# A change to a kernel

A Trainium2 kernel in Tile. Each change is traced through the code before it is run; then its result is given, and at the end why.

## The inputs

From the reference program:

~~~python
D_MODEL = 1024
BATCH = 1
SEQ = 256
DEPTH = 2
ROPE_THETA = 500000.0
EPS = 1e-6
NEG = -1e30
Q_BLOCK = 128
GROUP_WIDTH = D_MODEL // 4
D_MIX = 4 * GROUP_WIDTH
MLA_HEADS = 4
MLA_NOPE = 64
MLA_ROPE = 32
MLA_QK = MLA_NOPE + MLA_ROPE
MLA_V = GROUP_WIDTH // MLA_HEADS
MLA_Q_RANK = 256
MLA_KV_RANK = 128
CONV_WIDTH = 3
SG_CHUNK = 128
SG_GROUPS = 4
SG_GDIM = GROUP_WIDTH // SG_GROUPS
MOBA_HEADS = 4
MOBA_HD = GROUP_WIDTH // MOBA_HEADS
MOBA_ROT = MOBA_HD // 4
MOBA_BLOCK = 256
MOBA_TOPK = 3
SPLIT_SIZES = (
    MLA_Q_RANK, MLA_KV_RANK, MLA_ROPE, GROUP_WIDTH,
    GROUP_WIDTH, GROUP_WIDTH, GROUP_WIDTH, GROUP_WIDTH,
    GROUP_WIDTH, GROUP_WIDTH, GROUP_WIDTH,
    GROUP_WIDTH, GROUP_WIDTH, GROUP_WIDTH, GROUP_WIDTH,
)
D_IN = 3488
D_POOL = D_MODEL // 2
POOL_WINDOWS = (2, 4, 8, 16)
N_POOL_GROUPS = len(POOL_WINDOWS)
POOL_GROUP = D_POOL // N_POOL_GROUPS
D_ATTN = D_MODEL // 2
HEAD_DIM = 64
N_HEADS = D_ATTN // HEAD_DIM
D_IN_2 = D_POOL + 3 * D_ATTN
def setup_inputs(seed=0):
    out = dict(first_inputs(seed))
    for name, value in second_inputs(seed + 1).items():
        if name != "x":
            out[name + "_2"] = value
    return out
def setup_inputs(seed=0):
    import zlib
    import numpy as np
    out = dict(_drawn_inputs(seed))
    spreads = {}
    factors = {'mla_q_norm_g': 6.355,
     'mla_kv_norm_g': 3.014,
     'mla_q_g': 4.115,
     'mla_k_nope_g': 6.266,
     'mla_k_rope_g': 7.763,
     'sg_ln_b': 4.148,
     'moba_q_g': 5.501,
     'moba_k_g': 7.067}
    for name, (base, spread) in spreads.items():
        noise = np.random.default_rng([zlib.crc32(name.encode()), seed]).standard_normal(out[name].shape)
        drawn = base * np.exp(spread * noise) if base else spread * noise
        out[name] = __import__('jax').numpy.asarray(drawn.astype(out[name].dtype))
    for name, factor in factors.items():
        out[name] = (out[name] * factor).astype(out[name].dtype)
    return out
~~~

## The kernel

This version passes the check below. Parts that the changes do not touch are left out, as marked.

~~~python
import math
from contextlib import ExitStack
import numpy as np
import concourse.bass as bass
from concourse import mybir
F32 = mybir.dt.float32
F32R = mybir.dt.float32r
BF16 = mybir.dt.bfloat16
I32 = mybir.dt.int32
AF = mybir.ActivationFunctionType
ALU = mybir.AluOpType
AX = mybir.AxisListType
PSUM = bass.MemoryType.PSUM
P = 128
D = 1024
T = 256
NT = 2
KD = D // P
# ... lines 19 to 21 left out
F_EXP = 3584
# ... lines 23 to 33 left out
def _host_consts():
# ... lines 35 to 39 left out
    before = (row < col).astype(np.float32)
# ... lines 41 to 52 left out
    for g, w in enumerate(POOL_WINDOWS):
        t_in = np.arange(T)[:, None]
        t_out = np.arange(T)[None, :]
# ... lines 56 to 72 left out
def _laid_out(x):
    f = lambda name: np.asarray(x[name])
    cols = [f(n).reshape(-1, P) for n, _ in _GAINS]
    for l in range(2):
        cols += [f("mla_q_norm_g")[l].reshape(-1, P), f("mla_kv_norm_g")[l].reshape(-1, P), f("sg_b")[l]]
    rows = [np.concatenate([f(n)[l].reshape(-1) for n, _ in _ROWS]) for l in range(2)]
    return {
        "c_cols": np.ascontiguousarray(np.concatenate(cols).T),
        "c_rows": np.stack(rows),
        "c_xT": np.ascontiguousarray(f("x")[0].T),
# ... lines 83 to 87 left out
class _Weights:
    def __init__(self, model, plan, halves):
        self.m, self.nc = model, model.nc
        self.plan, self.halves = plan, halves
        self.rings, self.spare = [], []
        self.loaded = self.taken = self.freed = self.reached = 0
        self.raw, self.split, self.whole, self.rest = {}, {}, set(), []
        self.at, self.piece = 0, 0
        self.pieces = self.fine = 4
        self.allow = math.inf
    def add_ring(self, pool, bufs, first=None, between=None):
        self.rings.append([pool, bufs, bufs])
        self.load(first, between)
    def load(self, most=None, between=None):
        while self.loaded < len(self.plan) and most != 0:
            most = most and most - 1
            ring = next((r for r in self.rings if r[2]), None)
            if ring is None and not self.spare:
                return
            src = self.plan[self.loaded]
            a, b = src.shape[1], src.shape[2]
            if ring:
                t = ring[0].tile([P, 2048], F32, name="raw", tag="raw", bufs=ring[1])
                ring[2] -= 1
                halves = [t[:, : a * b // 2], t[:, a * b // 2 : a * b]]
# ... lines 113 to 127 stand in the diff
    def _room(self):
# ... lines 129 to 135 stand in the diff
        if part == 0:
            self.split[key] = tuple(
                self.m.split_pool.tile([P, 1024], F32R, name=x, tag=x, bufs=self.halves) for x in ("whi", "wlo"))
        hi, lo = self.split[key]
        w = a * b // self.pieces
        c = slice(part * w, (part + 1) * w)
        src = halves[i // per][:, c]
        self.nc.scalar.activation(hi[:, c], src, AF.Copy)
        self.rest.append((key, part == per - 1, i == self.pieces - 1, hi[:, c], lo[:, c], src, self.m.weave.clock["scalar"]))
        self.piece += 1
        if self.piece == self.pieces:
            self.at, self.piece = j + 1, 0
    def _low(self):
        key, half, tile, hi, lo, src, _ = self.rest.pop(0)
        self.allow -= 1
        self.nc.vector.tensor_sub(lo, src, hi.bitcast(F32))
        if half:
            _, a, b, _, _ = self.raw[key[0]]
            self.split[key] = tuple(v[:, : a * b // 2].rearrange("p (a b) -> p a b", b=b) for v in self.split[key])
            self.whole.add(key)
        if tile:
            ring = self.raw.pop(key[0])[3]
            if ring:
                ring[2] += 1
                self.load()
    def tick(self):
# ... lines 162 to 168 stand in the diff
        while self.rest and self.allow > 0:
            key, when = self.rest[0][0], self.rest[0][-1]
            if 2 * key[0] + key[1] >= self.reached + AHEAD and (
                    clock["vector"] > t + 0.4 or when > max(t, clock["vector"]) + 0.4):
                break
            self._low()
        weave.now = before
    def take(self, n=1):
        def tile(j0, a):
            def row(j):
                key = (j0, 2 * j // a)
                self.reached = max(self.reached, 2 * j0 + key[1])
                while key not in self.whole:
                    if self.rest:
                        self._low()
                    else:
                        assert self._room()
                        self._high()
                return [v[:, j % (a // 2), :] for v in self.split[key]]
            return row
        out = [tile(self.taken + i, self.plan[self.taken + i].shape[1]) for i in range(n)]
        self.taken += n
        return out
    def lend(self, *halves):
        self.spare.append(halves)
        self.load()
    def slot(self):
        ring = self.rings[-1]
        assert self.loaded == len(self.plan) and ring[2]
        ring[2] -= 1
        return ring[0].tile([P, 2048], F32, name="raw", tag="raw", bufs=ring[1])
    def free(self):
        key = (self.freed // 2, self.freed % 2)
        del self.split[key]
        self.freed += 1
def _ap3(w, k0, nk, c0, c1):
    return w[k0 * P : (k0 + nk) * P, c0:c1].rearrange("(k p) c -> p k c", p=P)
class _Event:
    def __init__(self, weave):
        self.weave = weave
        self.done, self.time = False, 0.0
    def set(self):
        self.done, self.time = True, self.weave.now.ready
class _Task:
    def __init__(self, gen, ready):
        self.gen, self.ready, self.wake = gen, ready, ready
        self.event = None
class _Use:
    def __init__(self, free):
        self.free = self.last = free
        self.parts = []
class _Weave:
    LAT = 0.2
    def __init__(self):
        self.clock = dict.fromkeys(("tensor", "vector", "scalar", "gpsimd", "dma"), 0.0)
        self.uses, self.rings = {}, {}
        self.bulk = self.now = _Task(None, 0.0)
        self.tasks = []
        self.idle = lambda: None
    @property
    def t(self):
        return self.clock["tensor"]
    @t.setter
    def t(self, v):
        self.clock["tensor"] = v
    def event(self):
        return _Event(self)
    def use(self, ap):
        tile = ap.tensor
        use = self.uses.get(tile.name)
        if use is None:
            ring = self.rings.setdefault(tile.tag, [])
            n = tile.tag_meta.bufs
            use = self.uses[tile.name] = _Use(ring[-n].last if len(ring) >= n else 0.0)
            ring.append(use)
# ... lines 244 to 258 left out
    def begin(self, engine, outs, ins):
# ... lines 260 to 265 left out
        return max([start] + [self.use(ap).free + self.LAT for ap in outs])
    def end(self, engine, outs, ins, time):
        for ap in ins:
            use = self.use(ap)
            use.last = max(use.last, time)
        for ap in outs:
            use = self.use(ap)
            use.last = max(use.last, time)
            for lo, hi in self.spans(ap):
                use.parts = [p for p in use.parts if p[0] < lo or p[1] > hi] + [(lo, hi, time, engine)]
        self.now.before, self.now.ready = self.now.ready, time
    def note(self, engine, cost, outs, ins):
        time = max(self.clock[engine], self.begin(engine, outs, ins)) + cost
        self.clock[engine] = time
        self.end(engine, outs, ins, time)
    def aside(self):
        self.now.ready = self.now.before
    def spawn(self, gen, delay=0.0):
        self.tasks.append(_Task(gen, self.now.ready + delay))
    def spawn_for(self, ap, gen):
        self.tasks.append(_Task(gen, self.begin(None, [], [ap])))
    def _first(self):
        for s in self.tasks:
            if s.event is not None and s.event.done:
                s.wake = s.ready = max(s.ready, s.event.time)
                s.event = None
        return min((s for s in self.tasks if s.event is None), key=lambda s: s.wake, default=None)
    def _step(self, s):
        self.now = s
        try:
            r = next(s.gen)
            if isinstance(r, _Event):
                s.event = r
            else:
                s.wake = s.ready + (r or 0.0)
# ... lines 301 to 303 left out
    def _poll(self):
        while True:
            s = self._first()
            if s is None or s.wake > self.t:
# ... lines 308 to 312 left out
    def run(self, bulk):
        for item in bulk:
            if item is None:
                self._poll()
                continue
            while not item.done:
# ... lines 319 to 323 left out
        while self.tasks:
# ... lines 325 to 327 left out
class _Engine:
    def __init__(self, model, name, engine):
        self.model, self.name, self.engine = model, name, engine
        self.table = None
    def __getattr__(self, op):
        f = getattr(self.engine, op)
        def call(out, *args, **kw):
# ... lines 335 to 338 left out
            if op == "dma_start":
                start = max(weave.clock["dma"], weave.begin("dma", outs, ins) + 2.0, weave.t)
                weave.clock["dma"] = start + int(np.prod(out.shape)) / 90e3
                weave.end("dma", outs, ins, weave.clock["dma"])
# ... lines 343 to 359 left out
            self.table = f
        return 0.1 + n / 1220.0 + 0.19 * two + 1.3 * switch
class _Core:
    def __init__(self, model, nc):
        self.nc = nc
        for name in ("tensor", "vector", "scalar", "gpsimd", "sync"):
            setattr(self, name, _Engine(model, name, getattr(nc, name)))
# ... lines 367 to 374 stand in the diff
        self.const = pool("const")
        self.keep = pool("keep")
        self.small = pool("small")
        self.raw_pool = pool("rawp")
        self.split_pool = pool("splitp")
        self.psum = pool("psum", space=PSUM)
        self.raw_bufs = raw_bufs
        self.pairs = 0
        self.W = _Weights(self, self._plan(), SPLIT_HALVES)
        self.weave.idle = self.W.tick
        self.gbase, r = {}, 0
        for name, w in _GAINS:
            self.gbase[name] = r
            r += w
        for l in range(2):
            self.gbase["mla", l], self.gbase["sgb", l] = r, r + 3
            r += 7
        self.gcol = self.const.tile([P, a["c_cols"].shape[1]], F32, name="gcol")
        nc.scalar.dma_start(self.gcol, a["c_cols"])
        self.x = self.keep.tile([P, NT, D], F32, name="x")
        self.mats = self.const.tile([P, 3, P], F32, name="mats")
        self.ident, self.causal, self.upper = (self.mats[:, i, :] for i in range(3))
        self.mhalf = self.const.tile([P, 16], F32, name="mhalf")
        nc.gpsimd.memset(self.mhalf, -0.5)
        self.zeros = self.const.tile([P, 256], BF16, name="zeros")
        nc.vector.memset(self.zeros, 0.0)
        self.keep_warm(WARM[0])
        nc.scalar.activation(self.const.tile([P, 1], F32, name="table"), self.mhalf[:, :1], AF.Sin)
    def late_loads(self):
        nc, a = self.nc, self.a
        for tb in range(NT):
# ... lines 406 to 417 left out
    def _plan(self):
        a, plan = self.a, []
        for l in range(2):
            for _, c0, c1 in self.B1_CHUNKS:
                for k in (0, 4):
                    plan.append(_ap3(a["w_in"][l], k, 4, c0, c1))
            for g in self.B1_OUT:
                plan.append(_ap3(a["w_out"][l], 2 * g, 2, 0, D))
        for l in range(2):
            for _, c0, c1 in self.B2_CHUNKS:
                for k in (0, 4):
                    plan.append(_ap3(a["w_in_2"][l], k, 4, c0, c1))
            for g in self.B2_OUT:
                plan.append(_ap3(a["w_out_2"][l], 2 * g, 2, 0, D))
            if l == 0:
                for c0 in range(0, F_DENSE, 512):
                    n = min(512, F_DENSE - c0)
                    nk = 2048 // n
                    for w in (a["ffn_wg_2"][0], a["ffn_wu_2"][0]):
                        for k in range(0, KD, nk):
                            plan.append(_ap3(w, k, nk, c0, c0 + n))
                for k in range(0, F_DENSE // P, 2):
                    plan.append(_ap3(a["ffn_wd_2"][0], k, 2, 0, D))
            else:
                for e in range(N_EXP):
                    for c in range(F_EXP // 512 + 1):
                        if c < F_EXP // 512:
                            for k in (0, 4):
                                plan.append(_ap3(a["moe_wg_2"][0, e], k, 4, c * 512, c * 512 + 512))
                                plan.append(_ap3(a["moe_wu_2"][0, e], k, 4, c * 512, c * 512 + 512))
                        if c:
                            for k in (4 * c - 4, 4 * c - 2):
                                plan.append(_ap3(a["moe_wd_2"][0, e], k, 2, 0, D))
                n = 6 * (F_EXP // 512)
                base = len(plan) - N_EXP * n
                for e in range(N_EXP - 1):
                    j = base + (e + 1) * n
                    plan[j - 2 : j + 4] = plan[j : j + 4] + plan[j - 2 : j]
        return plan
    def mm(self, name="mm"):
        return self.psum.tile([P, 512], F32, name=name, tag="mm", bufs=4)
    def at(self, name="at"):
        return self.psum.tile([P, 512], F32, name=name, tag="at", bufs=2)
    def tr(self, name="tr"):
        return self.psum.tile([P, 512], F32, name=name, tag="tr", bufs=2)
    def st(self, shape, name="st"):
        n = int(np.prod(shape[1:]))
        t = self.small.tile([P, 16], F32, name=name, tag="st", bufs=48)
        v = t[:, :n]
        if len(shape) == 3:
            v = v.rearrange("p (a b) -> p a b", b=shape[2])
        return v
    def rstd(self, ms, shape, name="rstd"):
        nc = self.nc
        v = self.st(shape, name + "v")
        nc.gpsimd.tensor_scalar(v, ms, EPS, None, op0=ALU.add)
        r = self.st(shape, name)
        e = self.mhalf[:, : int(np.prod(shape[1:]))]
        if len(shape) == 3:
            e = e.rearrange("p (a b) -> p a b", b=shape[2])
        nc.gpsimd.tensor_tensor(r, v, e, op=ALU.pow)
        return r
    def sumsq(self, src, out, scale):
        j = self.small.tile([P, D], BF16, name="junk", tag="gT", bufs=2)
        self.nc.scalar.activation(j[:, : src.shape[-1]], src, AF.Square, scale=scale, accum_out=out)
    def _rope_tables(self):
# ... lines 484 to 493 left out
        nc.vector.tensor_scalar(kk, ang, 1.0 / (2.0 * math.pi), magic, op0=ALU.mult, op1=ALU.add)
        nc.vector.tensor_scalar(kk, kk, -magic, None, op0=ALU.add)
        yield None
        rest = 2.0 * math.pi
        for bits in (8, 9, 9, None):
            if bits is None:
# ... lines 500 to 504 left out
            nc.vector.scalar_tensor_tensor(ang, kk, -piece, ang, op0=ALU.mult, op1=ALU.add)
# ... lines 506 to 511 left out
        nc.vector.tensor_scalar(ang, ang, -1.0, math.pi / 2, op0=ALU.mult, op1=ALU.add)
# ... lines 513 to 516 left out
        for half, o in ((16, 0), (8, 16)):
            cc = c.tile([P, NT, 2 * half], F32, name=f"cc{half}")
            ss = c.tile([P, NT, 2 * half], F32, name=f"ss{half}")
            for j in range(2):
                nc.vector.tensor_copy(cc[:, :, j * half : (j + 1) * half], cos[:, :, o : o + half])
            nc.vector.tensor_scalar(ss[:, :, :half], sin[:, :, o : o + half], -1.0, None, op0=ALU.mult)
            nc.vector.tensor_copy(ss[:, :, half:], sin[:, :, o : o + half])
            self.rope[half] = (cc, ss)
    def apply_rope(self, v, half, nh, pool):
        nc = self.nc
        cc, ss = self.rope[half]
        s = [P, NT, nh, 2 * half]
        sh = [P, NT, nh, half]
# ... lines 530 to 532 left out
        nc.vector.tensor_tensor(w[:, :, :, :half], v[:, :, :, half:], _bc(ss[:, :, None, :half], sh), op=ALU.mult)
        nc.vector.tensor_tensor(w[:, :, :, half:], v[:, :, :, :half], _bc(ss[:, :, None, half:], sh), op=ALU.mult)
        nc.vector.tensor_tensor(v, u, w, op=ALU.add)
    def xT_pair(self, *names):
        tag = f"xT{self.pairs % 3}"
        self.pairs += 1
        return [self.keep.tile([P, 4, T], F32R, name=x, tag=tag, bufs=2) for x in names]
    def xT_tiles(self):
        pairs = [self.xT_pair("xTh", "xTl") for _ in range(2)]
        return [p[0] for p in pairs], [p[1] for p in pairs]
    def keep_warm(self, n):
        ps = self.mm("warm")
        for _ in range(n):
            self.nc.tensor.matmul(ps[:, :256], self.zeros[:, :P], self.zeros, start=True, stop=True)
    def transposes(self, srcs, rows=P):
        ps = self.tr()
# ... lines 549 to 551 left out
    def gain_T(self, src, g0, hi, lo, k0, tb):
# ... lines 553 to 558 left out
        nc.scalar.activation(h, t, AF.Copy)
        nc.vector.tensor_sub(w, t, h.bitcast(F32))
    def split_T(self, srcs, hi, lo):
# ... lines 562 to 564 left out
        nc.scalar.activation(hi, p3, AF.Copy)
        nc.vector.tensor_sub(lo, p3, hi.bitcast(F32))
    def mm3(self, ps, xh, xl, wh, wl, start, stop):
        nc = self.nc
        nc.tensor.matmul(ps, xh, wh, start=start, stop=False)
        nc.tensor.matmul(ps, xh, wl, start=False, stop=False)
        nc.tensor.matmul(ps, xl, wh, start=False, stop=stop)
# ... lines 572 to 574 left out
        n.ready = [[self.weave.event() for _ in range(2)] for _ in range(NT)]
# ... lines 576 to 579 left out
    def norm_scale(self, n, tb):
        ms = self.st([P, 1], "ms")
# ... lines 582 to 584 left out
    def add(self, tb, c, acc, scale=None):
# ... lines 586 to 591 left out
    def norm_side(self, n, tb, c, acc, scale=None):
# ... lines 593 to 603 left out
        W = self.W
# ... lines 605 to 608 left out
        for tb, i, j in order:
# ... lines 610 to 624 left out
    def out_proj(self, hi, lo, order, ready, done, ahead=None, free=None):
        W = self.W
        n = len(order)
        acc = [None] * NT
        for i in range(n - 1):
            last = i == n - 2
# ... lines 631 to 641 left out
            for tb in range(NT):
# ... lines 643 to 650 left out
                for s, j, c in units:
                    k = 2 * order[i + s] + j
                    wh, wl = rows[s](j)
                    cs = slice(c * 512, (c + 1) * 512)
                    end = last and (s, j) == kk[-1]
# ... lines 656 to 662 left out
    def attention(self, pool, name, qT, kT, v, v_ready, o, scale, diag, off, done=None):
        nc = self.nc
        S4 = [P, 4, P]
        for tb in range(NT):
# ... lines 667 to 687 left out
            for kb in range(tb + 1):
                for h in range(4):
                    nc.scalar.activation(ss[kb][:, h, :], ss[kb][:, h, :], AF.Exp, bias=nm[:, h : h + 1],
                                         scale=scale, accum_out=den[:, kb, h : h + 1])
# ... lines 692 to 721 left out
        for tb in range(NT):
# ... lines 723 to 753 left out
    def b1_layer(self, l, pool, n, nxt, aux):
        nc, weave = self.nc, self.weave
# ... lines 756 to 759 left out
        yh, yl = [None] * KD, [None] * KD
# ... lines 761 to 766 left out
        def mla():
            A = c["A"]
            ms = self.st([P, NT, 3], "ms3")
# ... lines 770 to 898 left out
        def conv():
# ... lines 900 to 910 left out
            ob.append(pool.tile(S3, F32, name="ob", tag="w1", bufs=1))
# ... lines 912 to 979 left out
    def first_norm(self, n, pool):
# ... lines 981 to 992 left out
        for i in range(4):
            for j in range(2):
# ... lines 995 to 997 left out
                nc.scalar.activation(h, xt[i][:, j, :], AF.Copy, scale=g)
                nc.vector.scalar_tensor_tensor(w, xt[i][:, j, :], g, h.bitcast(F32), op0=ALU.mult, op1=ALU.subtract)
            for _ in range(2):
                self.W._high()
                self.W._low()
        for r in n.ready:
            for e in r:
                e.set()
        return self.b1_aux(0, pool, nc.sync)
    def early(self, n):
        for tb in range(NT):
# ... lines 1009 to 1021 left out
    def b2_mixer(self, l, pool, n, nxt, ahead=None, last=None):
        nc, a, weave = self.nc, self.a, self.weave
# ... lines 1024 to 1030 left out
        got = {name: self.weave.event() for name, _, _ in self.B2_CHUNKS}
        pool_ready, out_ready = ([self.weave.event() for _ in range(NT)] for _ in range(2))
        added = [[self.weave.event() for _ in range(2)] for _ in range(NT)]
        pool_r, out_r = [None] * NT, [None] * NT
        att = [[self.weave.event() for _ in range(NT)] for _ in range(2)]
        yh, yl = [None] * KD, [None] * KD
        kp = pool.tile([P, 4, T], F32, name="kp")
        o = pool.tile([P, NT, 8, 64], F32, name="o")
        sl = lambda b: slice(b * P, (b + 1) * P)
        isq = 1.0 / math.sqrt(512.0)
        def q_side():
            yield None
            for tb in range(NT):
                p3 = self.transposes([c["q"][:, tb, sl(i)] for i in range(4)])
                for j in range(2):
                    r = slice(64 * j, 64 * j + 64)
                    nc.scalar.activation(qz[r, :, j, sl(tb)], p3[r], AF.Copy)
                yield None
        def k_side():
# ... lines 1050 to 1053 left out
            for g in range(2):
                weave.spawn(att_side(g), 1.0 * g)
# ... lines 1056 to 1061 left out
        def y_half(k0):
            h, w = self.xT_pair("yTh", "yTl")
            for j in range(4):
                yh[k0 + j], yl[k0 + j] = h[:, j, :], w[:, j, :]
            return h, w
        def pool_side():
            u = c["u"]
            yield None
            dT = pool.tile([P, 4, T], F32, name="dT")
            for g0 in (0, 2):
                ps = self.at()
                for j in range(2):
                    g = g0 + j
                    c0 = j * T
                    ug = lambda tb: u[:, tb, g * P : (g + 1) * P]
                    nc.tensor.matmul(ps[:, c0 : c0 + P], ug(0), pm[:, g, 0, :], start=True, stop=True)
                    nc.tensor.matmul(ps[:, c0 + P : c0 + T], ug(0), pm[:, g, 1, :], start=True, stop=False)
                    nc.tensor.matmul(ps[:, c0 + P : c0 + T], ug(1), pm[:, g, 2, :], start=False, stop=True)
                nc.vector.tensor_copy(dT[:, g0 : g0 + 2, :], ps.rearrange("p (g t) -> p g t", t=T))
# ... lines 1081 to 1083 left out
            for tb in range(NT):
                ps = self.at()
# ... lines 1086 to 1090 left out
                pool_ready[tb].set()
                pool_r[tb] = scale(z[:, tb, :])
        def scale(v):
            ms = self.st([P, 1], "ms")
            self.sumsq(v, ms, isq)
            return self.rstd(ms, [P, 1])
        def out_side():
            h, w = y_half(4)
            o3 = o.rearrange("p b h d -> p b (h d)")
            for tb in range(NT):
# ... lines 1101 to 1103 left out
                out_ready[tb].set()
                out_r[tb] = scale(o3[:, tb, :])
        def out_done(tb, c, acc):
            self.add(tb, c, acc, out_r[tb])
            added[tb][c].set()
        def pool_done(tb, c, acc):
            weave.spawn((last or self.norm_side)(nxt, tb, c, acc, pool_r[tb]))
            if last and tb == NT - 1:
                self.W.allow = 0
        starts = {"q": q_side, "k": k_side, "u": pool_side}
        slot = {"u": "c_q"}
        for i, (name, _, _) in enumerate(self.B2_CHUNKS):
            t = c[name] = pool.tile([P, NT, 512], F32, name="c_" + name, tag=slot.get(name, "c_" + name), bufs=1)
            def done(tb, ps, t=t):
                nc.scalar.activation(t[:, tb, :], ps, AF.Copy, scale=n.rs[tb])
            yield from self.proj(n, 512, done, first=i == 0)
            got[name].set()
            if name in starts:
                weave.spawn(starts[name]())
            if name == "v":
                weave.spawn(out_side())
        yield from self.out_proj(yh, yl, self.B2_OUT[:2], [None, None, out_ready, out_ready], out_done)
        yield from self.out_proj(yh, yl, self.B2_OUT[2:], [pool_ready, pool_ready], pool_done, ahead, added)
    def ffn(self, pool, n, nxt):
        nc, weave = self.nc, self.weave
        nf = F_DENSE // P
        hh = pool.tile([P, nf, T], F32R, name="hh")
        hl = pool.tile([P, nf, T], F32R, name="hl")
        ready = [self.weave.event() for _ in range(nf // 2)]
        def h_side(c0, cols, tb, h):
            yield None
            f = slice(c0 // P, (c0 + cols) // P)
            t = slice(tb * P, (tb + 1) * P)
            p3 = self.transposes([h[:, i * P : (i + 1) * P] for i in range(cols // P)])
            nc.scalar.activation(hh[:, f, t], p3, AF.Copy)
            nc.vector.tensor_sub(hl[:, f, t], p3, hh[:, f, t].bitcast(F32))
            if tb == NT - 1:
                for i in range(c0 // 256, (c0 + cols) // 256):
                    ready[i].set()
        for c0 in range(0, F_DENSE, 512):
# ... lines 1144 to 1146 left out
            def gate_done(tb, ps, cols=cols, sg=sg):
                sg[tb] = pool.tile([P, 512], F32, name="sg", tag="sg", bufs=3)
                nc.scalar.activation(sg[tb][:, :cols], ps[:, :cols], AF.Silu, scale=n.rs[tb])
            def up_done(tb, ps, cols=cols, sg=sg, c0=c0):
# ... lines 1151 to 1153 left out
                weave.spawn(h_side(c0, cols, tb, h))
            yield from self.proj(n, cols, gate_done, KD // nk, nk, first=c0 == 0)
            yield from self.proj(n, cols, up_done, KD // nk, nk)
        yield from self.out_proj([hh[:, i, :] for i in range(nf)], [hl[:, i, :] for i in range(nf)],
                                 tuple(range(nf // 2)), ready, lambda tb, c, acc: weave.spawn(self.norm_side(nxt, tb, c, acc)))
    def moe(self, n):
        nc, weave = self.nc, self.weave
        W = self.W
        nch = F_EXP // 512
        for r in n.ready:
            for ev in r:
                yield ev
        weave.spawn(self.route(n))
        prev = None
        for e in range(N_EXP):
            st = self.experts[e]
            yield st["ready"][0]
            for c in range(nch):
                yield from self.gate_up(st, c, W)
                if prev is not None:
                    yield from self.down(*prev, W)
                prev = (st, c)
                if c == 3 and e + 1 < N_EXP:
                    weave.spawn(self.gather(self.experts[e + 1], self.rank[:, :, e + 1], self.scal[:, :, e + 1]))
        self.fg = W.slot()
        nc.sync.dma_start(self.fg[:, :D], self.a["final_norm_2"].partition_broadcast(P))
        self.res = W.slot()
        yield from self.down(*prev, W)
    def moe_setup(self, pool):
        nc, a = self.nc, self.a
        self.pool = pool
        self.W.fine = 2
        self.grow = [pool.tile([P, 512], F32, name="grow", tag=tag, bufs=1) for tag in ("yh", "yl")]
        for c in range(2):
            nc.gpsimd.dma_start(self.grow[c], a["norm_ffn_2"][1, c * 512 : (c + 1) * 512].partition_broadcast(P))
        self.xg = [v.bitcast(F32).rearrange("p a b -> p (a b)") for v in self.xT_pair("xg0", "xg1")]
        self.exact = pool.tile([P, 2, P], BF16, name="exact")
        nc.vector.tensor_copy(self.exact, self.mats2[:, 2:4, :])
        self.experts = [self.state() for _ in range(N_EXP)]
    def state(self):
        return {"ready": [self.weave.event() for _ in range(2)], "rg_ready": self.weave.event(),
                "h": [self.weave.event() for _ in range(F_EXP // 512)]}
    def tokens_side(self, n, tb, c, acc, scale=None):
        nc, x = self.nc, self.x
        cs = slice(c * 512, (c + 1) * 512)
        xs = self.add(tb, c, acc, scale)
        nc.gpsimd.tensor_tensor(self.xg[tb][:, cs], xs, self.grow[c], op=ALU.mult)
        self.weave.aside()
        end = tb == NT - 1 and c == 1
        if end:
            self.keep_warm(WARM[1])
            self.weave.aside()
        yield None
        if tb == 0 and c == 0:
            self.lg = self.at()
# ... lines 1209 to 1213 left out
        if end:
# ... lines 1215 to 1219 left out
        n.ready[tb][c].set()
        if c == 1:
            self.norm_scale(n, tb)
    def route(self, n):
# ... lines 1224 to 1227 left out
        ohs, ms = [self.st(E3, "oh") for _ in range(2)], []
        sel = pool.tile(E3, BF16, name="chosen")
        for i in range(2):
            m, eq, w = self.st(E2, "m"), self.st(E3, "eq"), self.st(E2, "w")
# ... lines 1232 to 1235 left out
            if i:
                for tb in range(NT):
                    nc.vector.scalar_tensor_tensor(sel[:, tb], eq[:, tb], w[:, tb : tb + 1], ohs[0][:, tb],
                                                   op0=ALU.is_equal, op1=ALU.add)
            nc.vector.tensor_tensor(ohs[i], eq, _bc(w[:, :, None], E3), op=ALU.is_equal)
            if i == 0:
                lg2 = self.st(E3, "lg2")
                nc.vector.scalar_tensor_tensor(lg2, ohs[0], -3.0e38, lg, op0=ALU.mult, op1=ALU.add)
                lg = lg2
            ms.append(m)
        pr = self.at()
# ... lines 1247 to 1250 left out
        off = self.st(E3, "off")
        nc.vector.tensor_scalar(off, sel, -BIG, BIG, op0=ALU.mult, op1=ALU.add)
        self.rank = pool.tile(E3, F32, name="rank")
        nc.vector.tensor_tensor(self.rank, pr[:, :16].rearrange("p (b e) -> p b e", b=NT), off, op=ALU.add)
        self.chosen, self.ohs, self.ms = sel, ohs, ms
        self.scal = pool.tile([P, NT, N_EXP, 2], F32, name="sc")
        yield from self.gather(self.experts[0], self.rank[:, :, 0], self.scal[:, :, 0], lambda: self.gates(n))
    def gates(self, n):
        nc, pool = self.nc, self.pool
        ohs, ms, rs, sel = self.ohs, self.ms, n.rs, self.chosen
        E3, E2 = [P, NT, N_EXP], [P, NT]
        pr = self.at()
        for tb in range(NT):
            nc.tensor.matmul(pr[:, :8], self.exact[:, 1, :], sel[:, tb, :], start=tb == 0, stop=tb == NT - 1)
        cm = self.st([P, 1], "cm")
# ... lines 1266 to 1268 left out
        ev = self.st(E2, "ev")
        nc.vector.tensor_sub(ev, ms[1], ms[0])
        for tb in range(NT):
            nc.scalar.activation(ev[:, tb : tb + 1], ev[:, tb : tb + 1], AF.Exp, scale=rs[tb])
        g1 = self.st(E2, "g1")
        nc.vector.tensor_scalar(g1, ev, 1.0, None, op0=ALU.add)
        nc.vector.reciprocal(g1, g1)
        g2 = self.st(E2, "g2")
        nc.vector.tensor_tensor(g2, g1, ev, op=ALU.mult)
        sc = self.scal
        for tb in range(NT):
            nc.vector.tensor_copy(sc[:, tb, :, 0], _bc(rs[tb], [P, N_EXP]))
        nc.vector.tensor_tensor(sc[:, :, :, 1], ohs[0], _bc(g1[:, :, None], E3), op=ALU.mult)
# ... lines 1282 to 1287 stand in the diff
        for tb in range(NT):
            nc.vector.tensor_scalar(sel[:, tb, :], self.iota, rank[:, tb : tb + 1], None, op0=ALU.is_equal)
        if between:
            self.W.allow = 2
# ... lines 1292 to 1298 stand in the diff
            for i in range(4):
                k = 4 * c + i
                for tb in range(NT):
                    nc.tensor.matmul(ps[:, i * P : (i + 1) * P], self.xg[tb][:, k * P : (k + 1) * P], sel[:, tb, :],
                                     start=tb == 0, stop=tb == NT - 1)
            if between:
                yield None
            p3 = ps.rearrange("p (k s) -> p k s", k=4)
            t = self.keep.tile([P, 4, T], F32R, name="xe", tag=tag, bufs=2)
            h, w = t[:, :, :P], t[:, :, P:]
            nc.scalar.activation(h, p3, AF.Copy)
# ... lines 1310 to 1312 left out
            s["ready"][c].set()
            self.W.allow = math.inf
            if not between or c:
                yield None
        if between:
            between()
            yield None
        s["T"] = pool.tile([P, NT, P], F32R, name="selT", tag="selT", bufs=2)
        ps = self.tr()
        for tb in range(NT):
            nc.tensor.transpose(ps[:, tb * P : (tb + 1) * P], sel[:, tb, :], self.ident)
        for tb in range(NT):
            nc.tensor.matmul(ps[:, 256:258], sel[:, tb, :], scal[:, tb], start=tb == 0, stop=tb == NT - 1)
        nc.scalar.activation(s["T"], ps[:, :256].rearrange("p (b t) -> p b t", b=NT), AF.Copy)
        s["rg"] = pool.tile([P, 2], F32, name="rg", tag="rg", bufs=2)
        nc.vector.tensor_copy(s["rg"], ps[:, 256:258])
        s["rg_ready"].set()
    def gate_up(self, s, c, W):
        pg, pu = self.mm(), self.mm()
        up = self.weave.event()
        for k0 in (0, 4):
            yield s["ready"][k0 // 4]
            for ps in (pg, pu):
                (row,) = W.take()
                for j in range(4):
                    k = k0 + j
                    self.mm3(ps, s["xh"][k], s["xl"][k], *row(j), k == 0, k == KD - 1)
                    if j % 2:
                        W.free()
                    if k == KD - 1:
                        if ps is pg:
                            self.weave.spawn(self.hidden(s, c, pg, pu, up))
                        else:
                            up.set()
                    W.tick()
                    yield None
    def hidden(self, s, c, pg, pu, up):
        nc = self.nc
        pool = self.pool
        yield s["rg_ready"]
        r = s["rg"][:, 0:1]
        sg = pool.tile([P, 512], F32, name="sg", tag="sg", bufs=1)
        nc.scalar.activation(sg, pg, AF.Silu, scale=r)
# ... lines 1356 to 1360 left out
        hh = pool.tile([P, 4, P], F32R, name="hh", tag="hh", bufs=2)
        hl = pool.tile([P, 4, P], F32R, name="hl", tag="hl", bufs=2)
        nc.scalar.activation(hh, p3, AF.Copy)
        nc.vector.tensor_sub(hl, p3, hh.bitcast(F32))
        s["h"][c].set()
        s["h"][c].val = (hh, hl)
    def down(self, s, c, W):
        yield s["h"][c]
        if c == 0:
            s["y"] = [self.at(), self.at()]
# ... lines 1371 to 1406 stand in the diff
        most = nc.values_load(self.count[0:1, 0:1], min_val=0, max_val=T)
        nch = F_EXP // 512
        with tc.If(most > P):
            with tc.For_i(0, N_EXP, 1) as e:
                w = [a[n][0, bass.ds(e, 1)].rearrange("o d f -> (o d) f") for n in ("moe_wg_2", "moe_wu_2", "moe_wd_2")]
                plan = []
                for c in range(nch + 1):
                    if c < nch:
                        for k in (0, 4):
                            for m in w[:2]:
                                plan.append(_ap3(m, k, 4, c * 512, c * 512 + 512))
                    if c:
                        for k in (4 * c - 4, 4 * c - 2):
                            plan.append(_ap3(w[2], k, 2, 0, D))
                rk = pool.tile([P, NT, 1], F32, name="rk")
                nc.vector.tensor_copy(rk, rank2[:, :, bass.ds(e, 1)])
                sc = pool.tile([P, NT, 1, 2], F32, name="sco")
                nc.vector.tensor_copy(sc, self.scal[:, :, bass.ds(e, 1), :])
                self.weave = _Weave()
                W = _Weights(self, plan, SPLIT_HALVES)
                W.fine = 2
                self.weave.idle = W.tick
                W.add_ring(self.raw_pool, self.raw_bufs)
                s = self.state()
                def bulk():
                    self.weave.spawn(self.gather(s, rk[:, :, 0], sc[:, :, 0, :]))
                    for c in range(nch + 1):
                        if c < nch:
                            yield from self.gate_up(s, c, W)
# ... lines 1436 to 1453 stand in the diff
        yield from self.block1(norms["norm_mix_2", 0])
        mats = self.const.tile([P, 5, P], F32, name="mats2")
        nc.gpsimd.dma_start(mats, a["c_mats2"])
        self.mats2 = mats
        self.d0, self.d1, self.iota = (mats[:, i, :] for i in (0, 1, 4))
        with tc.tile_pool(name="mix0", bufs=1) as pool:
            yield from self.b2_mixer(0, pool, norms["norm_mix_2", 0], norms["norm_ffn_2", 0])
# ... lines 1461 to 1466 left out
        self.even = True
        self.W.add_ring(self.ctx.enter_context(tc.tile_pool(name="rawe", bufs=1)), MOE_EARLY)
        mix = ExitStack()
        pool = mix.enter_context(tc.tile_pool(name="mix1", bufs=1))
        def ahead():
            mix.close()
            moe = self.ctx.enter_context(tc.tile_pool(name="moe", bufs=1))
            rawm = self.ctx.enter_context(tc.tile_pool(name="rawm", bufs=1))
            self.W.add_ring(rawm, MOE_RAW)
            self.moe_setup(moe)
            tag = f"xT{self.pairs % 3}"
            self.W.lend(*(self.keep.tile([P, 1024], F32, name="lent", tag=tag, bufs=2) for _ in range(2)))
        yield from self.b2_mixer(1, pool, norms["norm_mix_2", 1], norms["norm_ffn_2", 1], ahead, self.tokens_side)
# ... lines 1480 to 1490 stand in the diff
    "w_out", "norm_mix_2", "w_in_2", "w_pool_2", "pool_scale_2", "attn_gain_2", "w_out_2", "norm_ffn_2",
    "ffn_wg_2", "ffn_wu_2", "ffn_wd_2", "w_router_2", "moe_wg_2", "moe_wu_2", "moe_wd_2", "final_norm_2",
]
_NOT_DIRECT = [n for n, _ in _GAINS + _ROWS] + ["mla_q_norm_g", "mla_kv_norm_g", "sg_b", "sg_w", "w_router_2"]
_NOT_DIRECT.remove("norm_ffn_2")
def kernel(**inputs):
# ... lines 1497 to 1509 left out
    out = nc.dram_tensor("out_0_dram", (1, T, D), F32, kind="ExternalOutput").ap()
# ... lines 1511 to 1514 left out
~~~

## The check

Each version is built for the chip and then run in the instruction-level simulator with its race detector on. The run must end, and the outputs must be finite and agree with the reference within bounds. A version can fail by a data race, a semaphore race, a deadlock, NaN or inf, wrong values, a read of memory that it has not written, or a refusal by the build. The simulator fills memory that was never written with NaN and refuses most reads of bytes that still belong to an earlier tile. Tile gives a tile its slot at its first write; tiles of one tag take their slots in the order in which the code first writes them, while other ready work may be reordered; a deadlock over slots is found when the kernel is built.

## Change 1, to the kernel above

~~~diff
--- before.py
+++ after.py
@@ -113,15 +113,18 @@
             else:
                 t = None
                 halves = [v[:, : a * b // 2] for v in self.spare.pop()]
-            if t is None or between:
+            clock, when = self.m.weave.clock, []
+            if t is None or between or self.loaded == len(self.plan) - 1:
                 for i in range(2):
                     if between:
                         between()
                     dst = halves[i].rearrange("p (a b) -> p a b", b=b)
                     self.nc.sync.dma_start(dst, src[:, i * a // 2 : (i + 1) * a // 2, :])
+                    when.append(clock["dma"])
             else:
                 self.nc.sync.dma_start(t[:, : a * b].rearrange("p (a b) -> p a b", b=b), src)
-            self.raw[self.loaded] = (halves, a, b, ring, self.m.weave.clock["dma"])
+                when = [clock["dma"]] * 2
+            self.raw[self.loaded] = (halves, a, b, ring, when)
             self.loaded += 1
     def _half(self):
         return 2 * self.at + 2 * self.piece // self.pieces
@@ -129,7 +132,7 @@
         return self.at < self.loaded and self._half() < self.freed + self.halves
     def _high(self):
         if self.piece == 0:
-            self.pieces = self.fine
+            self.pieces = 4 if self.at == len(self.plan) - 1 else self.fine
         j, i, per = self.at, self.piece, self.pieces // 2
         halves, a, b, ring, when = self.raw[j]
         key, part = (j, i // per), i % per
@@ -162,7 +165,7 @@
         weave = self.m.weave
         before, weave.now = weave.now, _Task(None, weave.t)
         clock, t = weave.clock, weave.t
-        while self._room() and self.raw[self.at][4] <= t:
+        while self._room() and self.raw[self.at][4][self._half() % 2] <= t:
             if self._half() >= self.reached + AHEAD and clock["scalar"] > t + 0.6:
                 break
             self._high()
@@ -367,8 +370,9 @@
     def __getattr__(self, name):
         return getattr(self.nc, name)
 class _Model:
-    def __init__(self, tc, ctx, a, raw_bufs=3):
-        self.tc, self.ctx, self.a = tc, ctx, a
+    def __init__(self, tc, ctx, a, out, raw_bufs=3):
+        self.tc, self.ctx, self.a, self.out = tc, ctx, a, out
+        self.ms = [None] * NT
         self.weave = _Weave()
         nc = self.nc = _Core(self, tc.nc)
         pool = lambda name, **kw: ctx.enter_context(tc.tile_pool(name=name, bufs=1, **kw))
@@ -1282,6 +1286,8 @@
         t = self.st(E3, "t")
         nc.vector.tensor_tensor(t, ohs[1], _bc(g2[:, :, None], E3), op=ALU.mult)
         nc.vector.tensor_tensor(sc[:, :, :, 1], sc[:, :, :, 1], t, op=ALU.add)
+    def xe_tag(self):
+        return f"xT{(self.pairs + self.even) % 3}"
     def gather(self, s, rank, scal, between=None):
         nc, pool = self.nc, self.pool
         sel = pool.tile([P, NT, P], F32, name="sel", tag="sel", bufs=1)
@@ -1292,7 +1298,7 @@
         else:
             yield None
         s["xh"], s["xl"] = [], []
-        tag = f"xT{(self.pairs + 1) % 3}" if self.even else f"xT{self.pairs % 3}"
+        tag = self.xe_tag()
         self.even = not self.even
         for c in range(2):
             ps = self.tr()
@@ -1371,36 +1377,40 @@
         hh, hl = s["h"][c].val
         for i in range(2):
             (row,) = W.take()
-            for j in range(2):
+            end = c == F_EXP // 512 - 1 and i == 1
+            for n, j in ((0, 0), (0, 1), (1, 0), (1, 1)) if end else ((0, 0), (1, 0), (0, 1), (1, 1)):
                 k = 2 * i + j
                 wh, wl = row(j)
-                for n in range(2):
-                    cs = slice(n * 512, (n + 1) * 512)
-                    last = c == F_EXP // 512 - 1 and k == 3
-                    self.mm3(s["y"][n], hh[:, k, :], hl[:, k, :], wh[:, cs], wl[:, cs], c == 0 and k == 0, last)
-                    if n:
-                        W.free()
-                    if last and n:
-                        self.weave.spawn(self.scatter(s))
-                    W.tick()
-                    yield None
-    def scatter(self, s):
+                cs = slice(n * 512, (n + 1) * 512)
+                self.mm3(s["y"][n], hh[:, k, :], hl[:, k, :], wh[:, cs], wl[:, cs], c == 0 and k == 0, end and j == 1)
+                if n:
+                    W.free()
+                if end and j == 1:
+                    self.weave.spawn(self.scatter(s, n))
+                W.tick()
+                yield None
+    def scatter(self, s, n):
         nc, pool = self.nc, self.pool
         g = s["rg"][:, 1:2]
-        for n in range(2):
-            cs = slice(n * 512, (n + 1) * 512)
+        cs = slice(n * 512, (n + 1) * 512)
+        last = s is self.experts[-1]
+        if last and n:
+            yh, yl = (self.keep.tile([P, 512], F32R, name="y", tag=self.xe_tag(), bufs=2) for _ in range(2))
+        else:
             yh = pool.tile([P, 512], F32R, name="yh", tag="yh", bufs=1)
             yl = pool.tile([P, 512], F32R, name="yl", tag="yl", bufs=1)
-            nc.scalar.activation(yh, s["y"][n], AF.Copy, scale=g)
-            nc.vector.scalar_tensor_tensor(yl, s["y"][n], g, yh.bitcast(F32), op0=ALU.mult, op1=ALU.subtract)
-            yield None
-            for tb in range(NT):
-                ps = self.tr()
-                nc.tensor.matmul(ps, s["T"][:, tb, :], yh, start=True, stop=False)
-                nc.tensor.matmul(ps, s["T"][:, tb, :], yl, start=False, stop=True)
-                nc.vector.tensor_tensor(self.x[:, tb, cs], ps, self.x[:, tb, cs], op=ALU.add)
-                yield -1.0
-    def overflow(self, out):
+        nc.scalar.activation(yh, s["y"][n], AF.Copy, scale=g)
+        nc.vector.scalar_tensor_tensor(yl, s["y"][n], g, yh.bitcast(F32), op0=ALU.mult, op1=ALU.subtract)
+        yield None
+        for tb in range(NT):
+            ps = self.tr()
+            nc.tensor.matmul(ps, s["T"][:, tb, :], yh, start=True, stop=False)
+            nc.tensor.matmul(ps, s["T"][:, tb, :], yl, start=False, stop=True)
+            nc.vector.tensor_tensor(self.x[:, tb, cs], ps, self.x[:, tb, cs], op=ALU.add)
+            if last:
+                self.weave.spawn(self.final_side(tb, n))
+            yield -1.0
+    def overflow(self):
         tc, nc, pool, a = self.tc, self.nc, self.pool, self.a
         rank2 = pool.tile([P, NT, N_EXP], F32, name="rank2")
         nc.vector.tensor_scalar(rank2, self.rank, -float(P), None, op0=ALU.add)
@@ -1436,18 +1446,32 @@
                         if c:
                             yield from self.down(s, c - 1, W)
                 self.weave.run(bulk())
-            self.final(out)
-    def final(self, out):
-        nc, x = self.nc, self.x
-        o = [self.fg[:, D:], self.res[:, :D]]
-        r = []
-        for tb in range(NT):
-            ms = self.st([P, 1], "mf")
-            self.sumsq(x[:, tb, :], ms, 1.0 / 32.0)
-            r.append(self.rstd(ms, [P, 1], "rf"))
-        for tb in range(NT):
-            nc.vector.scalar_tensor_tensor(o[tb], x[:, tb, :], r[tb], self.fg[:, :D], op0=ALU.mult, op1=ALU.mult)
-            nc.sync.dma_start(out[0, tb * P : (tb + 1) * P, :], o[tb])
+            for n in range(2):
+                for tb in range(NT):
+                    self.final(tb, n)
+    def final(self, tb, n):
+        nc = self.nc
+        v = (self.fg[:, D:], self.res[:, :D])[tb]
+        cs = slice(n * 512, (n + 1) * 512)
+        if n == 0:
+            self.ms[tb] = [self.st([P, 1], "mf") for _ in range(2)]
+        self.sumsq(self.x[:, tb, cs], self.ms[tb][n], 1.0 / 32.0)
+        nc.vector.tensor_tensor(v[:, cs], self.x[:, tb, cs], self.fg[:, cs], op=ALU.mult)
+        if n == 0:
+            return
+        m = self.st([P, 1], "mf")
+        nc.gpsimd.tensor_tensor(m, self.ms[tb][0], self.ms[tb][1], op=ALU.add)
+        r = self.rstd(m, [P, 1], "rf")
+        for c in range(2):
+            cs = slice(c * 512, (c + 1) * 512)
+            if tb:
+                nc.vector.tensor_scalar(v[:, cs], v[:, cs], r, None, op0=ALU.mult)
+            else:
+                nc.scalar.activation(v[:, cs], v[:, cs], AF.Copy, scale=r)
+            nc.sync.dma_start(self.out[0, tb * P : (tb + 1) * P, cs], v[:, cs])
+    def final_side(self, tb, n):
+        yield None
+        self.final(tb, n)
     def stream(self):
         tc, nc, a = self.tc, self.nc, self.a
         norms = {(k, l): self.new_norm(self.gbase[k] + 8 * l) for k in ("norm_mix_2", "norm_ffn_2") for l in range(2)}
@@ -1480,11 +1504,10 @@
         yield from self.moe(norms["norm_ffn_2", 1])
 def _build(tc, a, out):
     with ExitStack() as ctx:
-        m = _Model(tc, ctx, a)
+        m = _Model(tc, ctx, a, out)
         with tc.manual_schedule():
             m.weave.run(m.stream())
-        m.final(out)
-        m.overflow(out)
+        m.overflow()
 _INS = [
     "x", "positions", "norm_g", "w_in", "mla_q_norm_g", "mla_w_uq", "mla_kv_norm_g", "mla_w_ukv", "mla_q_g",
     "mla_k_nope_g", "mla_k_rope_g", "conv_w", "sg_ln_g", "sg_ln_b", "sg_w", "sg_b", "moba_q_g", "moba_k_g",
~~~

### Trace

1. The diff, hunk by hunk.
- `load`: the last plan entry gets two half DMAs; `raw[...][4]` becomes a list of two times.
- `_high`: the last tile is cut into 4 pieces. `tick`: indexes the time by half.
- `_Model`: stores `out`; adds `self.ms`.
- `xe_tag`: factors out the `xT*` tag name.
- `down`: loop flattened, order changed at the last tile, one `scatter` task per column half (tags `yh`, `yl`, `at`, `tr`).
- `scatter`: for the last expert's n=1, y tiles come from `keep` under an `xT` tag; spawns `final_side`.
- `overflow`/`final`: final norm per (tb, n), using `fg`, `res`, `st` tiles and the out DRAM tensor. `_build`: `m.final(out)` dropped.

2. Half loads. The last entry is `_ap3(wd, k, 2, 0, D)`, so a=2, b=1024. `halves[i]` is 1024 columns and rearranges to a=1; the source slices are 0:1 and 1:2. Both halves of the raw tile are filled. `when` has two entries on each path. `_low` unpacks five fields and ignores the last. Closed.

3. Pieces. For the last tile pieces=4, per=2, w=2048//4=512. Pieces 0..3 give half 0 columns 0:512 and 512:1024, then the same for half 1. `_half() % 2` is 2*piece//4, giving 0,0,1,1. At piece 0 a stale `pieces` divides zero. The `i == self.pieces - 1` flag is set at i=3, so the ring slot is returned once. Closed.

4. Is `self.ms` clobbered? `route` does `self.chosen, self.ohs, self.ms = sel, ohs, ms`, a list of two. `gates` reads it during expert 0's gather. `final` assigns `self.ms[tb]` for tb 0 and 1, so the list length fits, and only after an add of the last expert, so the router values are no longer needed. The collision does no harm.

5. Can `final(tb,1)` run before `final(tb,0)`, finding a router tile in `self.ms[tb]`? Each `final_side` becomes ready at the end of its add on the vector clock. That clock only grows, and `_first` picks the smallest wake. scatter 0's step for a given tb must precede scatter 1's. scatter 1 starts about two mm3 later and its own yl comes later on vector. The order (tb,0), (tb,1) follows.

6. Matmul order in `down`. In a normal tile, (n,j) = (0,0),(1,0),(0,1),(1,1), as before. In the end tile: (0,0),(0,1),(1,0),(1,1). `row(0)` is last called at the third trip, before that trip's `W.free()`; `row(1)` is last called at the fourth. Two frees per tile stay. Both halves must be live together, so the assert `_room()` needs a split ring of at least 2; SPLIT_HALVES is left out. `stop` falls at k=3 for each n: y[0] at trip 2, y[1] at trip 4. They are separate `at` tiles of 512 fp32, one bank each, so reading y[0] while PE writes y[1] is no bank collision.

7. Tags `yh`/`yl`, bufs=1, for experts other than the last: can scatter 1 write yh while scatter 0's yh is unread? scatter 0 books the activation (0.2 + 0.1 + 512/1220, about 0.7) and then the vector op (about 0.8), so it wakes near t+1.5. Trips 3 and 4 are six 512-column matmuls. If the left-out cost line books about 0.21 each, scatter 1 is spawned at t+1.3 and polled first. Its yh activation is then emitted before scatter 0's matmuls. Data stay safe: Tile holds the second yh until the first is released, after all its accessors.

8. Does that hold close a cycle? The second yh on ACT waits for scatter 0's tb=1 matmul on PE. That matmul needs yh0/yl0, both emitted earlier, and a `tr` slot. With two `tr` slots, tb=0 and tb=1 need no add of their own; older `tr` tiles have readers emitted before. scatter 0's wake after tb=0 is its add end minus 1.0; if that is below scatter 1's second wake near t+2.8, both of scatter 0's `tr` tiles come before scatter 1's.

9. A further route to a cycle: PE's gate_up products between trip 4 and the tb=1 matmul, about three mm3 or two weight halves. If their splits are emitted on ACT behind the held yh, and ACT keeps that order, the kernel locks. `tick` emits splits whenever raw data has arrived and the half is below `reached + AHEAD`, before the poll that starts scatter 1. A tile takes about 262144/90e3 = 2.9 us of DMA, while the last wd tile occupies its split plus 2.6 us of PE. The next gate tile has therefore normally arrived and been split by trip 4. AHEAD is left out, so this closes as likely, not proven.

10. Last expert, n=1. Gathers toggle `even` from True; after eight it is True, so `xe_tag` is pairs+1. Expert 7 used pairs+0 and xg holds pairs-1. The tag pairs+1 holds expert 6's xe tiles, already read. Two 2 KiB y tiles fit the two 4 KiB slots. In overflow `s` is a new state, so `last` is false.

11. `final`. Writes go to `fg[:, D:]` and `res[:, :D]`; `fg[:, :D]` is only read, after its DMA, which Tile orders. The halves' mean squares, each scaled by (1/32)^2 = 1/1024, add to the full mean. GpSimd touches SBUF only. v is x*g, then multiplied by r, on VectorE for tb=1 and ScalarE for tb=0, then stored. x is unchanged, so overflow can add to it and rerun all four (n, tb) calls in order. The rewritten out rows are ordered by Tile's dependencies. About ten `st` tiles against bufs=48 leave the pairs live.

12. `m.final(out)` is gone, but the last expert's scatter tasks spawn four `final_side` tasks, and `while self.tasks` drains them before `overflow`. Every out element is stored: tb 0..1, c 0..1.

13. Weighing. Values, indices and PSUM banks close. The riskiest access is scatter 1's write to `yh` with bufs=1 while scatter 0 is pending. It is held by Tile's release and freed by matmuls whose inputs precede it, with weight splits normally run ahead by `tick`. A slot deadlock is the one live fault, and it depends on left-out constants. A pass is the likelier forecast.

Verdict before the run: it passes the check (chance of passing: 62 in 100).

### Result

The version deadlocked.

~~~text
DeadlockException: Deadlock detected!
Tile yh_7198 (needed by I-7200, InstActivation from kernel.py::338) is waiting for a slot of tag 'yh' (without tag= or offset=, a tile's tag is its name) of pool 'moe' (bufs=1); all of that tag's slots are held by yh_7182.
Tile raw_7208 (needed by I-7209, InstDMACopy from kernel.py::338) is waiting for a slot of tag 'raw' (without tag= or offset=, a tile's tag is its name) of pool 'rawm' (bufs=5); all of that tag's slots are held by raw_6903, raw_7095, raw_7111, raw_7135, raw_7176.
If the tiles on a line above must be live at the same time, raise bufs= for their tag or give some of them another tag.
  line 1534, in kernel: with _tile.TileContext(nc) as tc:
~~~

## Trying a fix

yh_7198 (I-7200) waits for yh_7182, whose last matmul likely stands on PE behind a product that needs I-7200 or something held behind it. The raw_7208 line follows likely. Splitting `scatter` while keeping `yh` at bufs=1 set it off; one cure is to give its second half a slot whose readers are already emitted.

~~~diff
--- before.py
+++ after.py
@@ -1395,5 +1395,5 @@
         cs = slice(n * 512, (n + 1) * 512)
         last = s is self.experts[-1]
-        if last and n:
+        if n:
             yh, yl = (self.keep.tile([P, 512], F32R, name="y", tag=self.xe_tag(), bufs=2) for _ in range(2))
         else:
~~~

Every n=1 pair now takes the xT slots of the next gather. For an earlier expert these are its own xe slots, whose reads all precede the scatter; the gather two experts on refills them later. No pool grows. In overflow the tag is expert 7's, also read out. Left: an ordering cycle over `tr` or an overflow slot, both unlikely, or a second hidden fault in the final norm. Chance of passing: 83 in 100.

The patched version passed the check.

The pass confirms that taking the second half's tiles from `xe_tag()` removes the slot deadlock. It does not show which product or split closed the cycle, which the cause calls likely, and nothing was run on a chip. The patch cures the fault for the check: the two tasks of an expert no longer share `yh` and `yl`, and their overlap stays. In exchange, the `xT` slots of the next gather are held by the second half until its matmuls end.

## Why change 1 failed

The rule, from the message: a tag's slot must be free before the next tile of it is written. The message does not give the rest, which is inferred from the deadlock under `with tc.manual_schedule():`. There an instruction held for a slot also holds what follows it on its engine, so no reader of the slot's holder may depend on anything behind the held instruction.

Before the change, `scatter` was one generator that looped over `n`. It wrote the second `yh` only after the first half's matmuls and adds had been emitted, so code order alone kept the tag with `bufs=1` safe between the two halves.

On a chip. The build stops while the instructions are being ordered, so no program exists and nothing reaches a chip.

The trace in hindsight. Steps 8 and 9 went wrong. Step 7 had found the second `yh` emitted ahead of the first's readers, and step 9 named the cycle over the weight splits, then closed it with a timing estimate: the next tile "has therefore normally arrived and been split by trip 4". Nothing in the code enforces that. The task model's clock decides only emission order, and one expert boundary where a needed instruction falls behind the held activation is enough; seven experts' boundaries pass through this path.

The printed code gave the test: no event stands between the two tasks that replaced the one generator. Step 13 then forecast a pass over an ordering that no line guaranteed.

Step 8 took the order of the two tasks' matmuls from wakes of the same model, so it did not close the cycle either. Step 5 likewise derived an order from model times; there, too, no event stands between the halves, though no message faults it.

To carry over. When one generator that reuses a `bufs=1` tag is split into separately spawned tasks, check that an event or code order puts every reader of the first tile before the second tile's first write, or that no such reader depends on anything held behind that write, or give the second task slots whose readers are already emitted; an estimate of task times does not close that question.
